# Layer-norm statistics on the tensor engine: the sums over the first seven tiles are issued inside the last output tile, and the output loops are split to allow it

A Trainium2 kernel in raw Bass, reviewed for correctness before it was run.

## The reference

~~~python
import jax, jax.numpy as jnp
from jax import lax
import numpy as np
D_MODEL = 1024
BATCH = 1
SEQ = 512
DEPTH = 2
MEM_LEN = 256
D_FF = ((8 * D_MODEL // 3 + 255) // 256) * 256
D_MIX = D_MODEL
W_A = 3 * D_MIX // 8
W_B = 3 * D_MIX // 8
W_C = D_MIX - W_A - W_B
RG_BLOCK = 64
RG_HEADS = W_A // RG_BLOCK
RG_CONV_K = 4
RG_C = 8.0
GLA_HEADS = 4
GLA_DV = W_B // GLA_HEADS
GLA_DK = GLA_DV // 2
GLA_RANK = 16
GLA_TAU = 16.0
GLA_CHUNK = 64
CONV_K = 31
CONV_GROUPS = 4
XA_HEADS = 4
XA_HEAD_DIM = D_MODEL // XA_HEADS
ALPHA = (2.0 * DEPTH) ** 0.25
BETA = (8.0 * DEPTH) ** -0.25
EPS = 1e-5
SPLIT_SIZES = (W_A, W_A, GLA_HEADS * GLA_DK, GLA_HEADS * GLA_DK, W_B, W_B, GLA_RANK, 2 * W_C)
N_IN_COLS = 2 * W_A + 2 * GLA_HEADS * GLA_DK + 2 * W_B + GLA_RANK + 2 * W_C
kernel_name = "hybrid_rglru_gla_conformer_deepnorm"
def layer_norm(x, g, b):
    xf = x.astype(jnp.float32)
    mu = jnp.mean(xf, axis=-1, keepdims=True)
    var = jnp.mean(jnp.square(xf - mu), axis=-1, keepdims=True)
    y = (xf - mu) * lax.rsqrt(var + EPS)
    return (y * g + b).astype(x.dtype)
def swiglu(x, w_in, w_out):
    gate, up = jnp.split(x @ w_in, 2, axis=-1)
    return (jax.nn.silu(gate) * up) @ w_out
def causal_dwconv(x, w, b):
    k, c = w.shape
    y = lax.conv_general_dilated(x, w[:, None, :].astype(x.dtype), window_strides=(1,),
                                 padding=[(k - 1, 0)],
                                 dimension_numbers=("NWC", "WIO", "NWC"),
                                 feature_group_count=c)
    return y + b
def split_cols(h):
    idx = []
    acc = 0
    for s in SPLIT_SIZES[:-1]:
        acc += s
        idx.append(acc)
    return jnp.split(h, idx, axis=-1)
def _lin_combine(left, right):
    a1, b1 = left
    a2, b2 = right
    return a1 * a2, a2 * b1 + b2
def rglru_group(xa, ya, conv_w, conv_b, w_r, b_r, w_i, b_i, lam):
    bsz, s, w = xa.shape
    xc = causal_dwconv(xa, conv_w, conv_b)
    xh = xc.reshape(bsz, s, RG_HEADS, RG_BLOCK)
    r = jax.nn.sigmoid(jnp.einsum("bshi,hij->bshj", xh, w_r).reshape(bsz, s, w) + b_r)
    i = jax.nn.sigmoid(jnp.einsum("bshi,hij->bshj", xh, w_i).reshape(bsz, s, w) + b_i)
    log_a = -RG_C * r.astype(jnp.float32) * jax.nn.softplus(-lam.astype(jnp.float32))
    a = jnp.exp(log_a)
    u = jnp.sqrt(-jnp.expm1(2.0 * log_a)) * (i * xc).astype(jnp.float32)
    _, h = lax.associative_scan(_lin_combine, (a, u), axis=1)
    return (h * jax.nn.gelu(ya.astype(jnp.float32))).astype(xa.dtype)
def gla_chunked(q, k, v, log_alpha):
    bsz, s, h, dk = q.shape
    dv = v.shape[-1]
    n = s // GLA_CHUNK
    q = (q * (dk ** -0.5)).reshape(bsz, n, GLA_CHUNK, h, dk)
    k = k.reshape(bsz, n, GLA_CHUNK, h, dk)
    v = v.reshape(bsz, n, GLA_CHUNK, h, dv)
    bcum = jnp.cumsum(log_alpha.reshape(bsz, n, GLA_CHUNK, h, dk), axis=2)
    b_last = bcum[:, :, -1:]
    q_dec = q * jnp.exp(bcum)
    k_inv = k * jnp.exp(-bcum)
    scores = jnp.einsum("bnihd,bnjhd->bnhij", q_dec, k_inv)
    causal = jnp.tril(jnp.ones((GLA_CHUNK, GLA_CHUNK), dtype=bool))
    scores = jnp.where(causal, scores, 0.0)
    o_intra = jnp.einsum("bnhij,bnjhe->bnihe", scores, v)
    k_tail = k * jnp.exp(b_last - bcum)
    u = jnp.einsum("bnchd,bnche->bnhde", k_tail, v)
    decay = jnp.exp(b_last[:, :, 0])
    def step(state, inp):
        dec, inc = inp
        return dec[..., None] * state + inc, state
    init = jnp.zeros((bsz, h, dk, dv), jnp.float32)
    _, s_prev = lax.scan(step, init, (jnp.moveaxis(decay, 1, 0), jnp.moveaxis(u, 1, 0)))
    s_prev = jnp.moveaxis(s_prev, 0, 1)
    o_inter = jnp.einsum("bnihd,bnhde->bnihe", q_dec, s_prev)
    return (o_intra + o_inter).reshape(bsz, s, h, dv)
def gla_group(q, k, v, g, lr, w_gate, b_gate, norm_g):
    bsz, s, _ = q.shape
    f32 = jnp.float32
    gate_pre = (lr @ w_gate + b_gate).astype(f32)
    log_alpha = (jax.nn.log_sigmoid(gate_pre) / GLA_TAU).reshape(bsz, s, GLA_HEADS, GLA_DK)
    o = gla_chunked(q.astype(f32).reshape(bsz, s, GLA_HEADS, GLA_DK),
                    k.astype(f32).reshape(bsz, s, GLA_HEADS, GLA_DK),
                    v.astype(f32).reshape(bsz, s, GLA_HEADS, GLA_DV), log_alpha)
    o = o * lax.rsqrt(jnp.mean(jnp.square(o), axis=-1, keepdims=True) + EPS) * norm_g
    o = o.reshape(bsz, s, W_B) * jax.nn.silu(g.astype(f32))
    return o.astype(q.dtype)
def conformer_conv_group(c, dw_w, dw_b, gn_g, gn_b):
    bsz, s, _ = c.shape
    a, gate = jnp.split(c, 2, axis=-1)
    u = causal_dwconv(a * jax.nn.sigmoid(gate), dw_w, dw_b)
    uf = u.astype(jnp.float32).reshape(bsz, s, CONV_GROUPS, W_C // CONV_GROUPS)
    mu = jnp.mean(uf, axis=-1, keepdims=True)
    var = jnp.mean(jnp.square(uf - mu), axis=-1, keepdims=True)
    un = ((uf - mu) * lax.rsqrt(var + EPS)).reshape(bsz, s, W_C) * gn_g + gn_b
    return jax.nn.silu(un).astype(c.dtype)
def hybrid_mixer(x, w_in, rg_conv_w, rg_conv_b, rg_w_r, rg_b_r, rg_w_i, rg_b_i, rg_lambda,
                 gla_w_gate, gla_b_gate, gla_norm_g, cv_dw_w, cv_dw_b, cv_gn_g, cv_gn_b, w_out):
    xa, ya, q, k, v, g, lr, c = split_cols(x @ w_in)
    out_a = rglru_group(xa, ya, rg_conv_w, rg_conv_b, rg_w_r, rg_b_r, rg_w_i, rg_b_i, rg_lambda)
    out_b = gla_group(q, k, v, g, lr, gla_w_gate, gla_b_gate, gla_norm_g)
    out_c = conformer_conv_group(c, cv_dw_w, cv_dw_b, cv_gn_g, cv_gn_b)
    return jnp.concatenate([out_a, out_b, out_c], axis=-1) @ w_out
def memory_cross_attn(x, mem, w_q, w_kv, w_o):
    bsz, s, _ = x.shape
    m = mem.shape[1]
    q = (x @ w_q).reshape(bsz, s, XA_HEADS, XA_HEAD_DIM)
    k, v = jnp.split(mem @ w_kv, 2, axis=-1)
    k = k.reshape(bsz, m, XA_HEADS, XA_HEAD_DIM)
    v = v.reshape(bsz, m, XA_HEADS, XA_HEAD_DIM)
    scores = jnp.einsum("bshd,bmhd->bhsm", q, k).astype(jnp.float32) * (XA_HEAD_DIM ** -0.5)
    p = jax.nn.softmax(scores, axis=-1).astype(x.dtype)
    o = jnp.einsum("bhsm,bmhd->bshd", p, v).reshape(bsz, s, D_MODEL)
    return o @ w_o
def setup_inputs(seed: int = 0) -> dict:
    key = jax.random.key(seed)
    ks = iter(jax.random.split(key, 64))
    def nrm(shape, scale):
        return jax.random.normal(next(ks), shape, jnp.float32) * scale
    def gain(shape):
        return 1.0 + nrm(shape, 0.02)
    L = DEPTH
    u = jax.random.uniform(next(ks), (L, W_A), jnp.float32, minval=0.9, maxval=0.999)
    s_a = u ** (1.0 / RG_C)
    rg_lambda = jnp.log(s_a) - jnp.log1p(-s_a)
    xa_w_kv = jnp.concatenate([nrm((L, D_MODEL, D_MODEL), D_MODEL ** -0.5),
                               nrm((L, D_MODEL, D_MODEL), BETA * D_MODEL ** -0.5)], axis=-1)
    return {
        "x": nrm((BATCH, SEQ, D_MODEL), 1.0),
        "mem": nrm((BATCH, MEM_LEN, D_MODEL), 1.0),
        "ffn1_w_in": nrm((L, D_MODEL, 2 * D_FF), D_MODEL ** -0.5),
        "ffn1_w_out": nrm((L, D_FF, D_MODEL), BETA * D_FF ** -0.5),
        "ln1_g": gain((L, D_MODEL)),
        "ln1_b": nrm((L, D_MODEL), 0.02),
        "mix_w_in": nrm((L, D_MODEL, N_IN_COLS), D_MODEL ** -0.5),
        "rg_conv_w": nrm((L, RG_CONV_K, W_A), RG_CONV_K ** -0.5),
        "rg_conv_b": nrm((L, W_A), 0.01),
        "rg_w_r": nrm((L, RG_HEADS, RG_BLOCK, RG_BLOCK), RG_BLOCK ** -0.5),
        "rg_b_r": nrm((L, W_A), 0.01),
        "rg_w_i": nrm((L, RG_HEADS, RG_BLOCK, RG_BLOCK), RG_BLOCK ** -0.5),
        "rg_b_i": nrm((L, W_A), 0.01),
        "rg_lambda": rg_lambda,
        "gla_w_gate": nrm((L, GLA_RANK, GLA_HEADS * GLA_DK), GLA_RANK ** -0.5),
        "gla_b_gate": nrm((L, GLA_HEADS * GLA_DK), 0.01),
        "gla_norm_g": gain((L, GLA_DV)),
        "cv_dw_w": nrm((L, CONV_K, W_C), CONV_K ** -0.5),
        "cv_dw_b": nrm((L, W_C), 0.01),
        "cv_gn_g": gain((L, W_C)),
        "cv_gn_b": nrm((L, W_C), 0.02),
        "mix_w_out": nrm((L, D_MIX, D_MODEL), BETA * D_MIX ** -0.5),
        "ln2_g": gain((L, D_MODEL)),
        "ln2_b": nrm((L, D_MODEL), 0.02),
        "xa_w_q": nrm((L, D_MODEL, D_MODEL), D_MODEL ** -0.5),
        "xa_w_kv": xa_w_kv,
        "xa_w_o": nrm((L, D_MODEL, D_MODEL), BETA * D_MODEL ** -0.5),
        "ln3_g": gain((L, D_MODEL)),
        "ln3_b": nrm((L, D_MODEL), 0.02),
        "ffn2_w_in": nrm((L, D_MODEL, 2 * D_FF), D_MODEL ** -0.5),
        "ffn2_w_out": nrm((L, D_FF, D_MODEL), BETA * D_FF ** -0.5),
        "ln4_g": gain((L, D_MODEL)),
        "ln4_b": nrm((L, D_MODEL), 0.02),
    }
def reference(x, mem, ffn1_w_in, ffn1_w_out, ln1_g, ln1_b, mix_w_in, rg_conv_w, rg_conv_b,
              rg_w_r, rg_b_r, rg_w_i, rg_b_i, rg_lambda, gla_w_gate, gla_b_gate, gla_norm_g,
              cv_dw_w, cv_dw_b, cv_gn_g, cv_gn_b, mix_w_out, ln2_g, ln2_b, xa_w_q, xa_w_kv,
              xa_w_o, ln3_g, ln3_b, ffn2_w_in, ffn2_w_out, ln4_g, ln4_b):
    for l in range(DEPTH):
        x = layer_norm(ALPHA * x + 0.5 * swiglu(x, ffn1_w_in[l], ffn1_w_out[l]), ln1_g[l], ln1_b[l])
        mix = hybrid_mixer(x, mix_w_in[l], rg_conv_w[l], rg_conv_b[l], rg_w_r[l], rg_b_r[l],
                           rg_w_i[l], rg_b_i[l], rg_lambda[l], gla_w_gate[l], gla_b_gate[l],
                           gla_norm_g[l], cv_dw_w[l], cv_dw_b[l], cv_gn_g[l], cv_gn_b[l],
                           mix_w_out[l])
        x = layer_norm(ALPHA * x + mix, ln2_g[l], ln2_b[l])
        x = layer_norm(ALPHA * x + memory_cross_attn(x, mem, xa_w_q[l], xa_w_kv[l], xa_w_o[l]),
                       ln3_g[l], ln3_b[l])
        x = layer_norm(ALPHA * x + 0.5 * swiglu(x, ffn2_w_in[l], ffn2_w_out[l]), ln4_g[l], ln4_b[l])
    return x
_drawn_inputs = setup_inputs
def setup_inputs(seed=0):
    import zlib
    import numpy as np
    out = dict(_drawn_inputs(seed))
    spreads = {}
    factors = {'rg_conv_b': 6.127,
     'rg_b_r': 8.0,
     'rg_b_i': 8.0,
     'gla_w_gate': 2.94,
     'gla_b_gate': 8.0,
     'gla_norm_g': 8.0,
     'cv_dw_b': 8.0,
     'cv_gn_g': 8.0,
     'cv_gn_b': 8.0}
    for name, (base, spread) in spreads.items():
        noise = np.random.default_rng([zlib.crc32(name.encode()), seed]).standard_normal(out[name].shape)
        drawn = base * np.exp(spread * noise) if base else spread * noise
        out[name] = __import__('jax').numpy.asarray(drawn.astype(out[name].dtype))
    for name, factor in factors.items():
        out[name] = (out[name] * factor).astype(out[name].dtype)
    return out
~~~

## The kernel before

This version passed the check below.

Parts that the change does not touch are left out, as marked.

~~~python
import concourse.bass as bass
from concourse import mybir
from contextlib import ExitStack
F32 = mybir.dt.float32
F32R = mybir.dt.float32r
U32 = mybir.dt.uint32
ALU = mybir.AluOpType
ACT = mybir.ActivationFunctionType
AX = mybir.AxisListType
LAYERS = 2
SEQ = 512
D = 1024
MEM = 256
D_FF = 2816
P = 128
KT = D // P
FT = D_FF // P
TT = SEQ // P
ALPHA = (2.0 * LAYERS) ** 0.25
EPS = 1e-5
W_A, W_B, W_C = 384, 384, 256
AT, CT = W_A // P, W_C // P
RG_K, CONV_K = 4, 31
HEADS, DK, DV, RANK, CHUNK = 4, 48, 96, 16, 64
NCHUNK = SEQ // CHUNK
LR_ROW = DV
MIXK = AT + HEADS + CT
XH, XD = 4, 256
XSCALE = XD ** -0.5
UNITS = 12
RAW, SPLIT = 4, 2
S_IN = (0, 120)
S_OUT = (44, 164)
S_MIX, S_MIXOUT, S_KV, S_Q, S_AO = 60, 80, 88, 104, 112
SLOTS = 180
V_SLOT = 13
def slot_width(s):
    if S_OUT[0] <= s < S_MIX or s >= S_OUT[1]:
        return FT // 2 * P
    if S_MIX + V_SLOT <= s < S_MIX + V_SLOT + 2:
        return 4 * W_B
# ... lines 42 to 44 left out
V_LN = 0
V_CW = 64
V_CB = V_CW + RG_K * AT
V_BR = V_CB + AT
V_BI = V_BR + AT
V_LAM = V_BI + AT
V_BG = V_LAM + AT
V_NG = V_BG + 2
V_DW = V_NG + 1
V_DB = V_DW + CONV_K * CT
V_GG = V_DB + CT
V_GB = V_GG + CT
NV = V_GB + CT
C_ID, C_ONE, C_B64, C_O96, C_MASK, C_START, C_AVG = 0, 128, 256, 384, 512, 640, 1152
NC_ = 1153
MIX_TILES = [("xa", 0, 0, 0), ("xa", 1, 0, 0), ("xa", 2, 0, 0), ("cg", 0, 0, 0), ("cg", 1, 1, 0),
# ... lines 61 to 63 left out
MIX_SLOT = {(k, i): n if n < 13 else n + 2 for n, (k, i, _, _) in enumerate(MIX_TILES)}
EVAC = ([("xa", 0), ("xa", 1), ("xa", 2), ("cg", 0), ("cg", 1), ("k", 0), ("k", 1), ("q", 0),
         ("g", 0), ("q", 1), ("g", 1)] + [("v", t) for t in range(4)] +
        [("g", 2), ("g", 3), ("ya", 0), ("ya", 1), ("ya", 2)])
EVACS = len(EVAC)
EV = {e: n + 1 for n, e in enumerate(EVAC)}
MIX_ORDER = [("r", 0), ("r", 1), ("c", 0), ("c", 1), ("h", 0), ("h", 1), ("r", 2), ("h", 2),
             ("h", 3)]
GN_BANK = (2, 1)
V_BANK = (4, 2)
def hybrid_decoder(nc, x_in, mem_in, consts_in, vecs_in, mats_in, w_in1, w_out1, w_in2, w_out2,
                   w_mix, w_v, w_mixout, w_kv, w_q, w_o, out):
    ctx = ExitStack()
    with ctx:
        def sb(name, shape, dt=F32):
            return ctx.enter_context(nc.sbuf_tensor(name, shape, dt))
        def sem(name):
            return ctx.enter_context(nc.semaphore(name))
# ... lines 82 to 95 left out
        with ExitStack() as part:
            h_hi = part.enter_context(nc.sbuf_tensor("h_hi", [P, FT, SEQ], F32R))
            h_lo = part.enter_context(nc.sbuf_tensor("h_lo", [P, FT, SEQ], F32R))
        with ExitStack() as part:
            tmp = part.enter_context(nc.sbuf_tensor("tmp", [P, 2 * FT * SEQ], F32))
        with ExitStack() as part:
            kT_hi = part.enter_context(nc.sbuf_tensor("kT_hi", [P, KT, MEM], F32R))
            kT_lo = part.enter_context(nc.sbuf_tensor("kT_lo", [P, KT, MEM], F32R))
            v_hi = part.enter_context(nc.sbuf_tensor("v_hi", [P, 2, D], F32R))
            v_lo = part.enter_context(nc.sbuf_tensor("v_lo", [P, 2, D], F32R))
            with ExitStack() as inner:
                mem_raw = inner.enter_context(nc.sbuf_tensor("mem_raw", [P, KT, MEM], F32))
                mem_hi = inner.enter_context(nc.sbuf_tensor("mem_hi", [P, KT, MEM], F32R))
                mem_lo = inner.enter_context(nc.sbuf_tensor("mem_lo", [P, KT, MEM], F32R))
                with ExitStack() as last:
                    k_st = last.enter_context(nc.sbuf_tensor("k_st", [P, KT, MEM], F32))
                    v_st = last.enter_context(nc.sbuf_tensor("v_st", [P, 2, D], F32))
                q_hi = inner.enter_context(nc.sbuf_tensor("q_hi", [P, KT, SEQ], F32R))
                q_lo = inner.enter_context(nc.sbuf_tensor("q_lo", [P, KT, SEQ], F32R))
            with ExitStack() as inner:
                probs = inner.enter_context(nc.sbuf_tensor("probs", [P, 2, TT, MEM], F32))
                pT_hi = inner.enter_context(nc.sbuf_tensor("pT_hi", [P, 2, SEQ], F32R))
                pT_lo = inner.enter_context(nc.sbuf_tensor("pT_lo", [P, 2, SEQ], F32R))
        region_end = ctx.enter_context(nc.sbuf_tensor("region", [P, 2 * FT * SEQ], F32))
        psum = ctx.enter_context(nc.psum_tensor("psum", [P, 8, SEQ], F32))
# ... lines 121 to 125 left out
        not_start = consts[:, C_START:C_START + SEQ]
        average = consts[:, C_AVG:C_AVG + 1]
        zsum, zsqsum = work[:, 0, :], work[:, 1, :]
        def zsq(m):
# ... lines 130 to 132 left out
        XA_W, U_W = SEQ + RG_K - 1, SEQ + CONV_K - 1
        xa_pad = tmp[:, 0:AT * XA_W].rearrange("p (t s) -> p t s", t=AT)
        u_pad = tmp[:, AT * XA_W:AT * XA_W + CT * U_W].rearrange("p (t s) -> p t s", t=CT)
        XC = [tile(6 + t) for t in range(AT)]
        RR = [tile(9 + t) for t in range(AT)]
        II = [tile(12 + t) for t in range(AT)]
        EE = [tile(15 + t) for t in range(AT)]
        TH = [xa_pad[:, t, 0:SEQ] for t in range(AT)]
        CC = [tile(18 + t) for t in range(CT)]
        SQ = [u_pad[:, t, 0:SEQ] for t in range(CT)]
        KK = [tile(20 + t) for t in range(2)]
        QQ = [tile(22 + t) for t in range(2)]
        GP = [tile(24 + t) for t in range(2)]
        CU = [tile(26 + t) for t in range(2)]
        EB = [tile(28 + t) for t in range(2)]
        KI = [tile(30 + t) for t in range(2)]
        v_tok = tmp[:, 32 * SEQ:35 * SEQ].rearrange("p (t e) -> p t e", t=TT)
        k_tok = tmp[:, 35 * SEQ:37 * SEQ].rearrange("p (t e) -> p t e", t=TT)
        SC = [tile(37 + t) for t in range(2)]
        lr = tile(37)[LR_ROW:LR_ROW + RANK, :]
        state = tmp[:, 39 * SEQ:42 * SEQ].rearrange("p (n g e) -> p n g e", n=NCHUNK, g=2)
        GG = [tile(42), tile(43), tile(20), tile(21)]
        YA = EE
        OO = [tile(9), tile(10), tile(11), tile(12)]
        OSQ = CU + EB
        RS = [tile(13), tile(14)]
        def mixed_tile(k):
            kind, i = MIX_ORDER[k]
            t = {"r": XC, "c": CC, "h": OO}[kind][i]
            return t[0:DV, :] if kind == "h" else t
        def mixed_rows(k):
            return DV if MIX_ORDER[k][0] == "h" else P
        consts_loaded = sem("consts_loaded")
        x_loaded = [sem(f"x_loaded{part}") for part in range(4)]
# ... lines 167 to 224 left out
        def bank(b, rows=P, cols=SEQ):
            return psum[0:rows, b, 0:cols]
        block = ctx.enter_context(nc.Block())
        @block.sync
        def _(sp):
            def load(dram, layer, s, i, j, per_layer, width):
                sp.wait_ge(slot_split, layer * SLOTS + s + 1)
                src = dram[bass.ds(layer * per_layer + i, 1)].rearrange("a p n -> (a p) n")
                sp.dma_start(raw[:, j, 0:width], src).then_inc(raw_loaded[j], 16)
            def stage(dram, layer, s0, n, width):
                with sp.Fori(0, n // RAW) as it:
                    for j in range(RAW):
                        load(dram, layer, it * RAW + (s0 + j), it * RAW + j, j, n, width)
            with sp.Fori(0, LAYERS) as layer:
                stage(w_in1, layer, S_IN[0], 44, 8 * P)
                stage(w_out1, layer, S_OUT[0], 16, 11 * P)
                for s in range(20):
                    if V_SLOT <= s < V_SLOT + 2:
                        load(w_v, layer, S_MIX + s, s - V_SLOT, s % RAW, 2, 12 * P)
                    else:
                        i = s if s < V_SLOT else s - 2
                        load(w_mix, layer, S_MIX + s, i, s % RAW, 18, 8 * P)
                for s in range(8):
# ... lines 248 to 262 left out
        def _(pool):
# ... lines 264 to 270 left out
            def split_first(layer, s):
# ... lines 272 to 277 left out
                nc.gpsimd.tensor_tensor(w_lo[:, s, 0:KT * P], src,
                                        w_hi[:, s, 0:KT * P].bitcast(F32),
                                        ALU.subtract).then_inc(slot_split, 1)
            def rest(layer, s0, n, first):
                with pool.Fori(first, n // RAW) as it:
                    for j in range(RAW):
                        split(layer, it * RAW + (s0 + j), j, slot_width(s0))
            def split_x(layer, c):
                for k in range(KT):
                    pool.wait_ge(x_hi_made, layer * 4 * KT + c * KT + k + 1)
                    nc.gpsimd.tensor_tensor(act_lo[:, k, :], x[:, k, :],
                                            act_hi[:, k, :].bitcast(F32),
                                            ALU.subtract).then_inc(x_split, 1)
            def ffn(layer, f, c):
                s0 = S_IN[f]
                for j in range(RAW):
                    if j == SPLIT:
                        split_x(layer, c)
                    if f == 0 and j < SPLIT:
                        split_first(layer, j)
                    else:
                        split(layer, s0 + j, j, slot_width(s0))
                rest(layer, s0, 44, 1)
                rest(layer, S_OUT[f], 16, 0)
            with pool.Fori(0, LAYERS) as layer:
                ffn(layer, 0, 0)
                for s in range(20):
                    if s == SPLIT:
                        split_x(layer, 1)
                    split(layer, S_MIX + s, s % RAW, slot_width(S_MIX + s))
                for s in range(8):
                    if s == SPLIT:
                        for k in range(MIXK):
                            pool.wait_ge(mixed_hi, layer * MIXK + k + 1)
                            rows = mixed_rows(k)
                            nc.gpsimd.tensor_tensor(act_lo[0:rows, k, :], mixed_tile(k),
                                                    act_hi[0:rows, k, :].bitcast(F32),
                                                    ALU.subtract).then_inc(mixed_split, 1)
                    split(layer, S_MIXOUT + s, s % RAW, slot_width(S_MIXOUT))
                rest(layer, S_KV, 16, 0)
                rest(layer, S_Q, 8, 0)
                rest(layer, S_AO, 8, 0)
                ffn(layer, 1, 3)
        @block.tensor
        def _(pe):
            pe.sem_inc(slot_multiplied, SPLIT)
            def passes(o, a_hi, a_lo, b_hi, b_lo, start, stop):
                nc.tensor.matmul(o, a_hi, b_hi, start=start, stop=False)
                nc.tensor.matmul(o, a_hi, b_lo, start=False, stop=False)
                return nc.tensor.matmul(o, a_lo, b_hi, start=False, stop=stop)
            def weight(r, u, rows=P):
                return (w_hi[0:rows, r, u * P:(u + 1) * P], w_lo[0:rows, r, u * P:(u + 1) * P])
            def act(k, rows=P):
                return act_hi[0:rows, k, :], act_lo[0:rows, k, :]
            def slot_ready(layer, s):
                pe.wait_ge(slot_split, layer * SLOTS + s + (RAW + 1))
            def tile_of(layer, s, o, r, operand, n, start=True, stop=True, rows=lambda k: P):
                pe.wait_ge(w_hi_made, layer * (SLOTS - 2) + s - 1)
                for k in range(n):
                    hi = weight(r, k, rows(k))[0]
                    b_hi, b_lo = operand(k, rows(k))
                    nc.tensor.matmul(o, hi, b_hi, start=start and k == 0, stop=False)
                    nc.tensor.matmul(o, hi, b_lo, start=False, stop=False)
                slot_ready(layer, s)
                for k in range(n):
                    last = nc.tensor.matmul(o, weight(r, k, rows(k))[1], operand(k, rows(k))[0],
                                            start=False, stop=stop and k == n - 1)
                last.then_inc(slot_multiplied, 1)
            def tokens_of(layer, s, n, outs, a_hi, a_lo, width, k0):
                r = s % SPLIT
                pe.wait_ge(w_hi_made, layer * (SLOTS - 2) + s - 1)
                for u in range(n):
                    for t, o in enumerate(outs):
                        for a in (a_hi, a_lo):
                            nc.tensor.matmul(o, a[:, k0 + u, t * P:(t + 1) * P],
                                             w_hi[:, r, u * width:(u + 1) * width],
                                             start=k0 + u == 0 and a is a_hi, stop=False)
                slot_ready(layer, s)
                for u in range(n):
                    for t, o in enumerate(outs):
                        last = nc.tensor.matmul(o, a_hi[:, k0 + u, t * P:(t + 1) * P],
                                                w_lo[:, r, u * width:(u + 1) * width],
                                                start=False, stop=k0 + u == KT - 1)
                last.then_inc(slot_multiplied, 1)
            def first_pair(layer, s, n, rows, hi_arrived, lo_arrived, act=act):
                slot_ready(layer, s)
                slot_ready(layer, s + 1)
                for k in range(n):
                    hi_arrived(k)
                    b_hi, b_lo = act(k, rows(k))
                    for j in range(2):
                        for part in range(2):
                            nc.tensor.matmul(bank(j), weight(j, k, rows(k))[part], b_hi,
                                             start=k == 0 and part == 0, stop=False)
                    lo_arrived(k)
                    for j in range(2):
                        last = nc.tensor.matmul(bank(j), weight(j, k, rows(k))[0], b_lo,
                                                start=False, stop=k == n - 1)
                        if k == n - 1:
                            last.then_inc(slot_multiplied, 1)
            def x_arrived(layer, c):
                return (lambda k: pe.wait_ge(x_hi_made, layer * 4 * KT + c * KT + k + 1),
                        lambda k: pe.wait_ge(x_split, layer * 4 * KT + c * KT + k + 1))
            def stats(layer, n):
                done = layer * 4 * KT + (n + 1) * KT
                pe.wait_ge(consts_loaded, 16)
                def total(a, source, before):
                    for t in range(TT):
                        last = nc.tensor.matmul(psum[:, 6, a * TT + t:a * TT + t + 1],
                                                source[:, t * P:(t + 1) * P], average,
                                                start=before and a == 0 and t == 0,
                                                stop=not before and a == 1 and t == TT - 1)
                    return last
                pe.wait_ge(z_summed, (layer * 4 + n + 1) * (KT - 1) + 2)
                total(0, zsum, True)
                total(1, zsqsum, True)
                pe.wait_ge(z_added, done + 2)
                total(0, x[:, KT - 1, :], False)
                pe.wait_ge(z_squared, done)
                total(1, zsq(KT - 1), False).then_inc(stats_ready, 1)
            def bcast(layer, n):
                pe.wait_ge(ident_made, 1)
                pe.wait_ge(scalars_split, layer * 4 + n + 1)
                for a in range(2):
                    for t in range(TT):
                        for part in range(2):
                            c = 8 * part + TT * a + t
                            last = nc.tensor.matmul(psum[:, 4 + a, t * P:(t + 1) * P],
                                                    small_split[:, c:c + 1].to_broadcast([P, P]),
                                                    ident_r[:, :], start=part == 0,
                                                    stop=part == 1)
                last.then_inc(bcast_ready, 1)
            def ffn(layer, f, c, n):
                base = layer * (2 * FT) + f * FT
                def pair(i, j, p0, first):
                    s = p0
                    pe.wait_ge(gate_silu, base + i + 1)
                    pe.wait_ge(h_made, base + i + 1)
                    if first:
                        first_pair(layer, s, KT, lambda k: P, *x_arrived(layer, c))
                        return
                    for g in range(2):
                        tile_of(layer, s + g, bank(2 * j + g), g, act, KT)
                pair(0, 0, S_IN[f], True)
                pair(1, 1, S_IN[f] + 2, False)
                with pe.Fori(1, FT // 2) as it:
                    for j in range(2):
                        pair(it * 2 + j, j, it * 4 + (S_IN[f] + 2 * j), False)
                with pe.Fori(0, KT // 2) as it:
                    for j in range(2):
                        pe.wait_ge(z_added, layer * 4 * KT + it * 2 + (n * KT + j + 1))
                        for r in range(2):
                            pe.wait_ge(h_split, base + (r + 1) * FT // 2)
                            tile_of(layer, it * 4 + (S_OUT[f] + 2 * j + r), bank(j), r,
                                    lambda u, rows: (h_hi[:, FT // 2 * r + u, :],
                                                     h_lo[:, FT // 2 * r + u, :]),
                                    FT // 2, r == 0, r == 1)
                stats(layer, n)
                bcast(layer, n)
            def out_rest(layer, s0, n, units, rows, act):
                with pe.Fori(1, KT // 2) as it:
                    for j in range(2):
                        pe.wait_ge(z_added, layer * 4 * KT + it * 2 + (n * KT + j + 1))
                        tile_of(layer, it * 2 + (s0 + j), bank(j), j, act, units, rows=rows)
            def mixer(layer):
                E = layer * EVACS
                def project(kind, i):
                    n = [t[0:2] for t in MIX_TILES].index((kind, i))
                    _, _, by_act, by_dve = MIX_TILES[n]
                    if by_act:
                        pe.wait_ge(evac, E + by_act)
                    if by_dve:
                        pe.wait_ge(ca_used, layer * CT + by_dve)
                    s = S_MIX + MIX_SLOT[kind, i]
                    tile_of(layer, s, bank(n % 4), s % SPLIT, act, KT)
                first_pair(layer, S_MIX, KT, lambda k: P, *x_arrived(layer, 1))
                project("xa", 2)
                for i in range(2):
                    project("cg", i)
                for i in range(2):
                    project("ca", i)
                pe.wait_ge(vectors_loaded, layer * 32 + 32)
                for t in range(AT):
                    pe.wait_ge(xc_ready, layer * AT + t + 1)
                    for g in range(2):
                        n = 2 * t + g
                        if n >= 4:
                            pe.wait_ge(rg_gate_read, layer * 6 + n - 3)
                        nc.tensor.matmul(bank(4 + n % 4), mats[:, (AT * g + t) * P:][:, 0:P],
                                         XC[t], start=True, stop=True).then_inc(rg_gate_ready, 1)
                for kind, i in (("k", 0), ("k", 1), ("q", 0), ("g", 0), ("q", 1)):
                    project(kind, i)
                pe.wait_ge(evac, E + EV["g", 0])
                pe.wait_ge(rg_gate_read, layer * 6 + 6)
                for g in range(2):
                    last = nc.tensor.matmul(bank(6 + g),
                                            mats[LR_ROW:LR_ROW + RANK, (2 * AT + g) * P:][:, 0:P],
                                            lr, start=True, stop=True)
                last.then_inc(gla_gate_ready, 1)
                project("g", 1)
                pe.wait_ge(gla_gate_read, layer + 1)
                for s in range(2):
                    tokens_of(layer, S_MIX + V_SLOT + s, 4,
                              [bank(4 + t, P, W_B) for t in range(TT)],
                              act_hi, act_lo, W_B, s * 4)
                project("g", 2)
                pe.wait_ge(evac, E + EV["v", 3])
                pe.wait_ge(gla_qk, layer * 2 + 2)
                for t in range(TT):
                    for g in range(2):
                        last = nc.tensor.transpose(
                            psum[:, 6 + t // 2, (t % 2 * 2 + g) * P:(t % 2 * 2 + g + 1) * P],
                            GP[g][:, t * P:(t + 1) * P], ident)
                last.then_inc(ktok_ready, 1)
                project("g", 3)
                pe.wait_ge(ktok_read, layer + 1)
                for n in range(NCHUNK - 1):
# ... lines 495 to 497 left out
                    for g in range(2):
                        last = nc.tensor.matmul(
                            psum[:, 4 + n % 2, g * 2 * DV:(g + 1) * 2 * DV],
                            k_tok[r0:r0 + CHUNK, t, g * P:(g + 1) * P],
                            v_tok[r0:r0 + CHUNK, t, g * 2 * DV:(g + 1) * 2 * DV],
                            start=True, stop=True)
                    last.then_inc(u_ready, 1)
                def scores(h):
                    if h < 2:
                        pe.wait_ge(state_ready, layer * (NCHUNK - 1) + NCHUNK - 1)
                    else:
                        pe.wait_ge(score_masked, layer * HEADS + h - 1)
                    g, r0 = h // 2, h % 2 * CHUNK
                    for t in range(TT):
                        cols = slice(t * P, (t + 1) * P)
                        last = nc.tensor.matmul(psum[:, 4 + h % 2, cols], KI[g][r0:r0 + CHUNK, cols],
                                                QQ[g][r0:r0 + CHUNK, cols], start=True, stop=True)
                    last.then_inc(score_ready, 1)
                def output(h):
# ... lines 517 to 519 left out
                    g, r0 = h // 2, h % 2 * CHUNK
                    for t in range(TT):
                        nc.tensor.matmul(psum[0:DV, 6 + h % 2, t * P:(t + 1) * P],
                                         v_tok[:, t, h * DV:(h + 1) * DV],
                                         SC[h % 2][:, t * P:(t + 1) * P], start=True, stop=False)
                        for n in (2 * t, 2 * t + 1):
                            if n:
                                cols = slice(n * CHUNK, (n + 1) * CHUNK)
                                last = nc.tensor.matmul(psum[0:DV, 6 + h % 2, cols],
                                                        state[r0:r0 + CHUNK, n, g, :],
                                                        QQ[g][r0:r0 + CHUNK, cols],
                                                        start=False, stop=n % 2 == 1)
                    last.then_inc(o_ready, 1)
                def group_norm(t, source, ready, signal):
                    pe.wait_ge(ready, layer * CT + t + 1)
                    if signal is gn_mean:
                        pe.wait_ge(evac, E + EV["g", 3 - t])
                    nc.tensor.matmul(bank(GN_BANK[t]), block64, source[t],
                                     start=True, stop=True).then_inc(signal, 1)
                def rms(h):
                    pe.wait_ge(o_read, layer * HEADS + h + 1)
                    if h < 2:
                        pe.wait_ge(score_masked, layer * HEADS + 3 + h)
                    else:
                        pe.wait_ge(rms_root, layer * HEADS + h - 1)
                    nc.tensor.matmul(bank(4 + h % 2, DV), ones96, OSQ[h][0:DV, :],
                                     start=True, stop=True).then_inc(rms_ready, 1)
                scores(0)
                scores(1)
# ... lines 549 to 566 left out
                first_pair(layer, S_MIXOUT, MIXK, mixed_rows,
                           lambda k: pe.wait_ge(mixed_hi, layer * MIXK + k + 1),
                           lambda k: pe.wait_ge(mixed_split, layer * MIXK + k + 1))
                out_rest(layer, S_MIXOUT, 1, MIXK, mixed_rows, act)
            def attention(layer):
                pe.wait_ge(mem_split, layer + 1)
                def k_tile(m):
                    if m < 2:
                        pe.wait_ge(gn_root, layer * CT + m + 1)
                    else:
                        pe.wait_ge(kv_read, layer * 12 + m - 1)
                    tile_of(layer, S_KV + m, bank(2 + m % 2, P, MEM), m % SPLIT,
                            lambda k, rows: (mem_hi[:, k, :], mem_lo[:, k, :]), KT)
                k_tile(0)
                k_tile(1)
                stats(layer, 1)
                k_tile(2)
                bcast(layer, 1)
                for m in range(3, KT):
                    k_tile(m)
                for half in range(2):
                    if half:
                        pe.wait_ge(kv_read, layer * 12 + 8)
                    else:
                        pe.wait_ge(y_centered, layer * 4 * KT + 2 * KT)
                    for s in range(4):
# ... lines 593 to 596 left out
                def q_tile(m):
                    pe.wait_ge(q_split, layer * KT + m + 1)
                    tile_of(layer, S_Q + m, bank(m % 2), m % SPLIT, act, KT)
                def scores(h):
                    pe.wait_ge(kv_split, layer * 2 + 2)
                    pe.wait_ge(q_split, layer * KT + 2 * h + 2 + 2)
                    if h >= 1:
                        pe.wait_ge(exp_ready, layer * XH + h)
                    for t in range(TT):
                        o = psum[:, 2 + t // 2, t % 2 * MEM:(t % 2 + 1) * MEM]
                        cols = slice(t * P, (t + 1) * P)
                        for u in range(2):
# ... lines 609 to 612 left out
                def turn(h):
                    pe.wait_ge(probs_ready, layer * XH + h + 1)
                    if h >= 1:
                        pe.wait_ge(pT_split, layer * XH + h)
                    for t in range(TT):
                        for m in range(2):
                            last = nc.tensor.transpose(psum[:, 4 + m, t * P:(t + 1) * P],
                                                       probs[:, h % 2, t, m * P:(m + 1) * P], ident)
                    last.then_inc(pT_ready, 1)
# ... lines 622 to 649 left out
                def ctx_operand(k, rows=P):
                    return q_hi[0:rows, k, :], q_lo[0:rows, k, :]
                first_pair(layer, S_AO, KT, lambda k: P, context_arrived,
                           lambda k: pe.wait_ge(ctx_split, layer * KT + k + 1), ctx_operand)
                out_rest(layer, S_AO, 2, KT, lambda k: P, ctx_operand)
                stats(layer, 2)
                bcast(layer, 2)
            with pe.Fori(0, LAYERS) as layer:
                ffn(layer, 0, 0, 0)
                mixer(layer)
# ... lines 660 to 662 left out
        def _(act):
            act.sem_inc(gate_silu, 2)
            A = nc.scalar.activation
# ... lines 666 to 684 left out
            def step(layer, s):
                n = s + SPLIT
                advance(layer, s, n % RAW, n // RAW, slot_width(n) if n < SLOTS else 0)
            def rounds(layer, s0, n, body, between=None, first=None):
                def adv(it, last):
                    def f(j):
                        m = j + SPLIT
                        if last:
                            step(layer, s0 + it * RAW + j)
                        else:
                            advance(layer, it * RAW + (s0 + j), m % RAW,
                                    it + (s0 // RAW + m // RAW), slot_width(s0))
                    return f
                if first:
                    body(0, adv(0, True), first)
                with act.Fori(1 if first else 0, n // RAW - 1) as it:
                    body(it, adv(it, False))
                if between:
                    between()
                body(n // RAW - 1, adv(n // RAW - 1, True))
            def squares(layer, n, s0, per_tile, between=None):
                A(small[:, 46:47], small[:, 47:48], ACT.Sqrt)
                def body(it, adv):
                    for j in range(RAW // per_tile):
# ... lines 709 to 714 left out
                        A(zsq(j), x[:, bass.ds(m, 1), :].rearrange("p a s -> p (a s)"),
                          ACT.Square).then_inc(z_squared, 1)
                rounds(layer, s0, KT * per_tile, body, between)
            def root(layer, n):
                act.wait_ge(var_ready, layer * 4 + n + 1)
# ... lines 720 to 728 left out
            def ffn(layer, f, n):
                base = layer * (2 * FT) + f * FT
                def body(it, adv, first=None):
                    for j in range(2):
                        adv(2 * j)
# ... lines 734 to 736 left out
                        if first:
                            first(layer, j)
                rounds(layer, S_IN[f], 2 * FT, body, first=decay_rates if f == 0 else None)
                squares(layer, n, S_OUT[f], 2)
                root(layer, n)
                for k in range(KT):
                    affine(layer, n, k)
            def decay_rates(layer, part):
# ... lines 745 to 747 left out
                if part == 0:
# ... lines 749 to 753 left out
                    A(l(2), l(1), ACT.Ln, bias=1.0).then_inc(lam_log, 1)
                else:
                    act.drain()
                    A(l(3), l(2), ACT.Tanh, scale=0.5).then_inc(lam_tanh, 1)
                A(small[:, 46:47], small[:, 47:48], ACT.Silu)
            def mixer(layer):
# ... lines 760 to 809 left out
                for s in range(2):
                    step(layer, S_MIX + V_SLOT + s)
                for t in range(TT):
                    A(v_tok[:, t, :], bank(4 + t, P, W_B), ACT.Copy).then_inc(evac, 1)
                act.wait_ge(gla_qk, layer * 2 + 2)
# ... lines 815 to 869 left out
            def attention(layer):
# ... lines 871 to 877 left out
                for k in range(KT):
                    affine(layer, 1, k)
                    if k % 2 == 1 and k // 2 < 4:
                        read_k(3 + k // 2)
                read_k(7)
# ... lines 883 to 892 left out
                def exps(h):
                    act.wait_ge(max_ready, layer * XH + h + 1)
                    if h >= 2:
                        act.wait_ge(pT_ready, layer * XH + h - 1)
                    for t in range(TT):
                        last = A(probs[:, h % 2, t, :],
                                 psum[:, 2 + t // 2, t % 2 * MEM:(t % 2 + 1) * MEM],
                                 ACT.Exp, scale=XSCALE,
                                 bias=small[:, 24 + h % 2 * 4 + t:25 + h % 2 * 4 + t],
                                 accum_out=small[:, 32 + h % 2 * 4 + t:33 + h % 2 * 4 + t])
                    last.then_inc(exp_ready, 1)
                def turned(h):
                    act.wait_ge(pT_ready, layer * XH + h + 1)
                    if h >= 1:
                        act.wait_ge(ctx_ready, layer * KT + 2 * h)
                    A(pT_hi[:, :, :], psum[:, 4:6, :], ACT.Copy).then_inc(pT_hi_made, 1)
                def context(h):
                    for e in range(2):
# ... lines 911 to 928 left out
                for k in range(KT):
                    affine(layer, 2, k)
            with act.Fori(0, LAYERS) as layer:
                act.drain()
                act.dma_start(vecs[:, :], vecs_in[bass.ds(layer, 1)].rearrange(
# ... lines 934 to 941 left out
        def _(dve):
            V = nc.vector
# ... lines 944 to 951 left out
            def vec(c, rows=P):
                return vecs[0:rows, c:c + 1]
            def done(layer, s):
                dve.wait_ge(slot_multiplied, layer * SLOTS + s + (SPLIT + 1))
            def xt(it, j):
                return x[:, bass.ds(it * 2 + j, 1), :].rearrange("p a s -> p (a s)")
            def residual(layer, n, s0, per_tile, alpha, between=None):
                dve.drain()
                V.memset(work[:, 0:2, :], 0.0)
                def tiles(it, last=False):
                    for j in range(2):
                        z = layer * 4 * KT + it * 2 + (n * KT + j)
                        done(layer, it * (2 * per_tile) + (s0 + (j + 1) * per_tile - 1))
                        V.scalar_tensor_tensor(xt(it, j), xt(it, j), alpha, bank(j), ALU.mult,
                                               ALU.add).then_inc(z_added, 1)
                        if last and j == 1:
                            return
                        dve.drain()
                        V.tensor_tensor(zsum, zsum, xt(it, j), ALU.add)
                        dve.wait_ge(z_squared, z + 1)
                        V.tensor_tensor(zsqsum, zsqsum, zsq(j), ALU.add).then_inc(z_summed, 1)
                if between:
                    with dve.Fori(0, KT // 4) as it:
                        tiles(it)
# ... lines 976 to 1031 left out
            def decay_rates(layer):
# ... lines 1033 to 1055 left out
                V.tensor_scalar(l(11), l(9), 4.0, None, ALU.mult)
                V.tensor_scalar(l(12), l(9), -8.0, None, ALU.mult).then_inc(lam_ready, 1)
            def mixer(layer):
                E = layer * EVACS
# ... lines 1060 to 1248 left out
def kernel(**inputs):
# ... lines 1250 to 1253 left out
    L = LAYERS
    f32 = np.float32
    def tiles(w, kt=KT):
        n = w.shape[2] // P
        return np.ascontiguousarray(
# ... lines 1259 to 1337 left out
    args = [nc.dram_tensor(n, t.shape, mybir.dt.from_np(t.dtype), kind="ExternalInput").ap()
            for n, t in arrays.items()]
    out = nc.dram_tensor("out", (P, KT, SEQ), F32, kind="ExternalOutput").ap()
# ... lines 1341 to 1345 left out
~~~

## The change

The layer-norm statistics have two parts: the running sums of the first seven residual tiles, and the contribution of the eighth. The change moves the matmuls of the first part into the last output tile, after its high-weight passes and before it waits for its low weights. The tensor engine then does them while it would otherwise wait, and only the eighth tile's matmuls remain on the path to the normalization. A `between` hook in `tile_of` carries the call, and the last trip of each output loop is peeled so that only that trip carries it.

~~~diff
--- before.py
+++ after.py
@@ -330,15 +330,18 @@
             def act(k, rows=P):
                 return act_hi[0:rows, k, :], act_lo[0:rows, k, :]
             def slot_ready(layer, s):
                 pe.wait_ge(slot_split, layer * SLOTS + s + (RAW + 1))
-            def tile_of(layer, s, o, r, operand, n, start=True, stop=True, rows=lambda k: P):
+            def tile_of(layer, s, o, r, operand, n, start=True, stop=True, rows=lambda k: P,
+                        between=None):
                 pe.wait_ge(w_hi_made, layer * (SLOTS - 2) + s - 1)
                 for k in range(n):
                     hi = weight(r, k, rows(k))[0]
                     b_hi, b_lo = operand(k, rows(k))
                     nc.tensor.matmul(o, hi, b_hi, start=start and k == 0, stop=False)
                     nc.tensor.matmul(o, hi, b_lo, start=False, stop=False)
+                if between:
+                    between()
                 slot_ready(layer, s)
                 for k in range(n):
                     last = nc.tensor.matmul(o, weight(r, k, rows(k))[1], operand(k, rows(k))[0],
                                             start=False, stop=stop and k == n - 1)
@@ -377,21 +380,22 @@
                             last.then_inc(slot_multiplied, 1)
             def x_arrived(layer, c):
                 return (lambda k: pe.wait_ge(x_hi_made, layer * 4 * KT + c * KT + k + 1),
                         lambda k: pe.wait_ge(x_split, layer * 4 * KT + c * KT + k + 1))
-            def stats(layer, n):
-                done = layer * 4 * KT + (n + 1) * KT
+            def total(a, source, before):
+                for t in range(TT):
+                    last = nc.tensor.matmul(psum[:, 6, a * TT + t:a * TT + t + 1],
+                                            source[:, t * P:(t + 1) * P], average,
+                                            start=before and a == 0 and t == 0,
+                                            stop=not before and a == 1 and t == TT - 1)
+                return last
+            def stats_before(layer, n):
                 pe.wait_ge(consts_loaded, 16)
-                def total(a, source, before):
-                    for t in range(TT):
-                        last = nc.tensor.matmul(psum[:, 6, a * TT + t:a * TT + t + 1],
-                                                source[:, t * P:(t + 1) * P], average,
-                                                start=before and a == 0 and t == 0,
-                                                stop=not before and a == 1 and t == TT - 1)
-                    return last
                 pe.wait_ge(z_summed, (layer * 4 + n + 1) * (KT - 1) + 2)
                 total(0, zsum, True)
                 total(1, zsqsum, True)
+            def stats(layer, n):
+                done = layer * 4 * KT + (n + 1) * KT
                 pe.wait_ge(z_added, done + 2)
                 total(0, x[:, KT - 1, :], False)
                 pe.wait_ge(z_squared, done)
                 total(1, zsq(KT - 1), False).then_inc(stats_ready, 1)
@@ -422,24 +426,34 @@
                 pair(1, 1, S_IN[f] + 2, False)
                 with pe.Fori(1, FT // 2) as it:
                     for j in range(2):
                         pair(it * 2 + j, j, it * 4 + (S_IN[f] + 2 * j), False)
-                with pe.Fori(0, KT // 2) as it:
+                def out_tiles(it, last):
                     for j in range(2):
                         pe.wait_ge(z_added, layer * 4 * KT + it * 2 + (n * KT + j + 1))
                         for r in range(2):
                             pe.wait_ge(h_split, base + (r + 1) * FT // 2)
                             tile_of(layer, it * 4 + (S_OUT[f] + 2 * j + r), bank(j), r,
                                     lambda u, rows: (h_hi[:, FT // 2 * r + u, :],
                                                      h_lo[:, FT // 2 * r + u, :]),
-                                    FT // 2, r == 0, r == 1)
+                                    FT // 2, r == 0, r == 1, between=(
+                                        (lambda: stats_before(layer, n))
+                                        if last and j == 1 and r == 0 else None))
+                with pe.Fori(0, KT // 2 - 1) as it:
+                    out_tiles(it, False)
+                out_tiles(KT // 2 - 1, True)
                 stats(layer, n)
                 bcast(layer, n)
             def out_rest(layer, s0, n, units, rows, act):
-                with pe.Fori(1, KT // 2) as it:
+                def tiles(it, last):
                     for j in range(2):
                         pe.wait_ge(z_added, layer * 4 * KT + it * 2 + (n * KT + j + 1))
-                        tile_of(layer, it * 2 + (s0 + j), bank(j), j, act, units, rows=rows)
+                        tile_of(layer, it * 2 + (s0 + j), bank(j), j, act, units, rows=rows,
+                                between=((lambda: stats_before(layer, n))
+                                         if last and j == 1 else None))
+                with pe.Fori(1, KT // 2 - 1) as it:
+                    tiles(it, False)
+                tiles(KT // 2 - 1, True)
             def mixer(layer):
                 E = layer * EVACS
                 def project(kind, i):
                     n = [t[0:2] for t in MIX_TILES].index((kind, i))
~~~

## The check

The check is the build for the chip, then a run in the instruction-level simulator with its race detector on. The run must end, and the outputs must be finite and agree with the reference within bounds. The ways it can end:

A. it passes
B. a data race: two accesses to the same memory (SBUF, PSUM or DRAM) that nothing orders, a PSUM bank conflict among them
C. a semaphore race: a wait that different increments can meet, or an increment or clear that is not ordered with a wait and can change what the wait sees
D. deadlock or hang: instructions wait on each other for ever, whether the build finds the cycle, the simulator stops, or the run times out
E. NaN or inf turns up in an output or on the way
F. wrong values: finite, but they differ from the reference by more than the check allows
G. a read of memory that was never written or still holds another tile's data, or an access out of bounds
H. the build refuses the kernel: no space, an operand or instruction that the hardware rules do not allow, or a check of the builder such as low-precision accumulation
I. the chip stops the program with an error

## The review, before the run

**Deadlock: the tensor engine now waits on `z_summed` in the middle of a tile.** This is the main risk. `stats_before` waits for `(layer * 4 + n + 1) * (KT - 1) + 2`, which is seven sums per residual plus an offset of 2. The vector engine's `tiles` returns before the sum when `last and j == 1`, so tiles 0 to 6 give exactly seven increments. Tile 7 is not needed.

The sum of tile 6 needs three things.
- It needs `done(...)` for tile 6's last slot. In the feed-forward parts that is `S_OUT[f] + 13`; in the other two it is `s0 + 6`. The tensor engine has signalled either slot before tile 7 begins.
- It needs the vector engine's add of tile 6, which precedes tile 7's add in program order.
- It needs `z_squared` for tile 6 from the scalar engine.

**Scalar engine order.** With `per_tile` 2, the last body covers slots 12 to 15. If each tile's `adv` calls come first and its square follows, square 6 comes after slots 12 and 13. The wait on slot 14 comes only later, and slot 14 is the one the tensor engine holds open. With `per_tile` 1, square 6 follows slot 6, and slot 7 is waited on later.

A cycle would need square 6 to lag behind tile 7's `adv`. Part of this body is not shown. The visible `A(zsq(j), x[:, bass.ds(m, 1), :]` in the same `j` iteration speaks against a lag. This place deserves the least trust.

**The `between` hooks on the vector and scalar engines.** On the vector engine the hook sits after tiles 0 to 3; on the scalar engine it sits before the last body. Tile 6 on the tensor engine already needs tile 4's `z_added` and the weights of slot 6, and both come after those hooks. So the hooks cannot depend on anything the tensor engine does from tile 6 on. The gpsimd splits and the loads do not wait on `z_summed`.

**PSUM bank 6.** The group now opens while bank 1 is accumulating. The Trainium skill's page on PSUM says a start clears written bits only in its own bank, so bank 1 keeps its partial sums. `first_pair` already interleaves two banks.
- For n=1 the group stays open across `k_tile(0)` and `k_tile(1)`, which write banks 2 and 3.
- Column 0 is still the only start, and the order of additions inside bank 6 is unchanged.

**Earlier readers of bank 6.**
- For n=0 and n=3, the preceding `bcast` waited on `scalars_split`, which derives from the previous statistics.
- For n=1, `rms` waited on `o_read` for every head, and after the k-token transposes the tensor engine waited on `ktok_read`.
- For n=2, `first_pair` waits on `context_arrived` and `ctx_split` for all eight tiles before `out_rest`.

The new position is after all of these.

**`zsum` and `zsqsum`.** The same `z_summed` wait guards the reads. Tile 7 never writes these buffers. The next `V.memset(work[:, 0:2, :], 0.0)` belongs to the next residual, past the `stats_ready` chain, and the moved matmuls precede that signal on the tensor engine.

**Coverage of calls.** `stats` runs for n=0 and n=3 after `out_tiles(KT // 2 - 1, True)`. It runs for n=1 and n=2 after an `out_rest`. Each therefore has exactly one `stats_before`, which also keeps the `consts_loaded` wait.

**Loop counts.** `Fori(0, 3)` plus trip 3 covers tiles 0 to 7. `Fori(1, 3)` plus trip 3 covers tiles 2 to 7 after `first_pair`. In the peeled trips the slots are S_OUT+12 to +15 and s0+6, s0+7, so `slot_multiplied` counts do not change. An integer `it` is valid in the wait expressions, since `k_tile` already passes integer slots.

**Python scope.** `total` now sits beside `stats` and closes over `average` and `psum`. The lambdas run at once, inside `tile_of`, so late binding is harmless.

**Numerics.** Operands and order within each accumulation are the same.

Chances: A 92%, B 2%, C 1%, D 3%, E 0.3%, F 0.7%, G 0.3%, H 0.5%, I 0.2%.
Forecast: A

## The result

The version passed the check.

## Why

The risky step is the tensor engine's new wait in the middle of a tile. In code order, `between()` stands before `last.then_inc(slot_multiplied, 1)`, so the engine now waits on `z_summed` while it still owes the increment for its current slot. This is safe only if nothing behind that sum needs that slot.

**The count.** The vector engine makes one `z_summed` increment per tile and leaves `tiles` at `if last and j == 1:` before the eighth. That is seven per residual, and the threshold is `(layer * 4 + n + 1) * (KT - 1) + 2`, with `KT - 1` equal to 7. The change keeps this threshold, which the version before also used when it passed. So the wait needs tiles 0 to 6 only.

**The slot held open.** In the feed-forward parts the hook is passed when `last and j == 1 and r == 0`. With `it` = 3 the slot is S_OUT+14. The vector engine's add of tile 6 waits, through `done(...)`, for S_OUT+13, which the tensor engine has already signalled. In the other two parts the open slot is `s0 + 7`, and tile 6 needs `s0 + 6`. The sum also needs the square of tile 6. Part of that scalar-engine body is left out, but the pass shows that it does not wait for the open slot.

**The `between` hooks of the other engines.** The feed-forward call `squares(layer, n, S_OUT[f], 2)` passes none. With one slot per tile, `rounds` runs its hook before steps 4 to 7. A step prepares slot `s + SPLIT`, so slot 6 comes from step 4, after the hook. The tensor engine cannot reach tile 7 with that hook still pending.

**Bank 6.** Its sums now start while bank 1 is accumulating. A start clears written bits only in its own bank. The one start remains at `a == 0 and t == 0` with `before` true, and the order of additions within bank 6 is the same. For n = 1 the group stays open over `k_tile(0)` and `k_tile(1)`, which write banks 2 and 3.

**The sums in `work`.** The same wait guards the earlier reads. The matmuls still come before the `stats_ready` increment in the tensor engine's order.

**Coverage.** Each `stats` call follows exactly one peeled trip. `Fori(0, 3)` plus trip 3 gives eight tiles. `Fori(1, 3)` plus trip 3 gives tiles 2 to 7, after `first_pair` has done tiles 0 and 1.

**Slips close to this change, the first two of which would have ended in a deadlock (not run).**
- With the hook on `j == 0`, the tensor engine would wait for tile 6's sum before it finished tile 6. The vector engine waits for that tile before it can add it, so both would stop.
- With `pe.wait_ge(z_added, done + 2)` moved along, the tensor engine would wait for tile 7's add inside tile 7, with the same end.
- Without `r == 0` in the feed-forward parts, `stats_before` would run twice and restart the group. On a chip, a fresh start on column 0 clears the bank's bits, and the second pass writes the same sums again.

The result does not show whether the wait for low weights really hides the moved matmuls. No timing is shown.

## On a chip

A simulator pass leaves open whether a chip run agrees and whether it is any faster; no chip run is shown. The page on PSUM in the Trainium skill, from measurements on trn2, limits a start's clearing to its own bank and written quadrants, which supports an open group in bank 6 beside groups in banks 1, 2 and 3.

## The review in hindsight

The forecast was right. The deciding step was to count what the new wait needs: "tiles 0 to 6 give exactly seven increments. Tile 7 is not needed", followed by naming the slot still unsignalled, S_OUT+14 or `s0 + 7`, and finding that tile 6's sum needs no slot later than the one before it.

It placed its least trust in the scalar engine's order, which is where a cycle could have hidden, and it said that part of that body is not visible.

Its argument on the scalar hook is terse. "The weights of slot 6" come after the hook only where a tile takes one slot. With two slots per tile, slot S_OUT+12 is prepared at step 10, before the last body. That case needs another fact, for example that the feed-forward call of `squares` passes no hook; the review does not state one. The conclusion is not affected.

## What to carry to other kernels

When a wait is moved earlier on one engine, list the increments that engine still owes at the new place, then walk back from the awaited semaphore and check that none of them is on the path. Count to the exact slot or tile: here the wait does not block itself in the last tile, because it needs no tile later than the one before. When the moved work opens a PSUM accumulation early, check that earlier readers of its bank are done by then, and which banks are started before it closes; on trn2 a start clears written bits only in its own bank and the quadrants it writes.
